# A change to a kernel

A Trainium2 kernel in Tile. Each change is traced through the code before it is run; then its result is given, and at the end why.

## The inputs

From the reference program:

~~~python
D_MODEL = 1024
BATCH = 1
SEQ = 512
DEPTH = 1
DEC_BATCH = 8
DEC_SEQ = 4
PAST_LEN = 256
PAGE_SIZE = 128
D_CONV = 512
CONV_WIDTH = 3
N_HEADS = 8
HEAD_DIM = 64
D_ATTN = N_HEADS * HEAD_DIM
Q_BLOCK = 128
N_GROUPS = 4
EXPERTS_PER_GROUP = 4
N_EXPERTS = N_GROUPS * EXPERTS_PER_GROUP
TOP_K = 2
D_EXPERT = 512
LN_EPS = 1e-5
DEEPNORM_ALPHA = (2 * DEPTH) ** 0.25
DEEPNORM_BETA = (8 * DEPTH) ** -0.25
N_IN = 3 * D_CONV + 3 * D_ATTN + N_HEADS + 2 * D_MODEL
SPLIT_POINTS = (D_CONV, 2 * D_CONV, 3 * D_CONV,
                3 * D_CONV + D_ATTN, 3 * D_CONV + 2 * D_ATTN, 3 * D_CONV + 3 * D_ATTN,
                3 * D_CONV + 3 * D_ATTN + N_HEADS, 3 * D_CONV + 3 * D_ATTN + N_HEADS + D_MODEL)
kernel_name = 'hybrid_conv_fox_hmoe_decode_step'
_drawn_inputs = setup_inputs
def setup_inputs(seed: int = 0) -> dict:
    key = jax.random.key(seed)
    ks = jax.random.split(key, 24)
    n_pages = PAST_LEN // PAGE_SIZE
    n_used = DEC_BATCH * n_pages
    n_pool = n_used + (n_used + 3) // 4
    f32 = jnp.float32
    nrm = lambda k, shape, s: jax.random.normal(k, shape, f32) * s
    page_table = jax.random.permutation(ks[0], n_pool)[:n_used].reshape(DEC_BATCH, n_pages).astype(jnp.int32)
    return {
        'x_prompt': nrm(ks[1], (BATCH, SEQ, D_MODEL), 1.0),
        'x_sample': nrm(ks[2], (DEC_BATCH, DEC_SEQ, D_MODEL), 1.0),
        'cache_k': nrm(ks[3], (DEPTH, n_pool, PAGE_SIZE, N_HEADS, HEAD_DIM), 1.0),
        'cache_v': nrm(ks[4], (DEPTH, n_pool, PAGE_SIZE, N_HEADS, HEAD_DIM), 1.0),
        'cache_logf': jax.nn.log_sigmoid(3.0 + nrm(ks[5], (DEPTH, n_pool, PAGE_SIZE, N_HEADS), 1.0)),
        'state_conv': nrm(ks[6], (DEPTH, DEC_BATCH, CONV_WIDTH - 1, D_CONV), 0.5),
        'page_table': page_table,
        'w_in': nrm(ks[7], (DEPTH, D_MODEL, N_IN), D_MODEL ** -0.5),
        'b_f': 3.0 + nrm(ks[8], (DEPTH, N_HEADS), 0.5),
        'conv_w': nrm(ks[9], (DEPTH, CONV_WIDTH, D_CONV), 0.5),
        'w_conv_out': nrm(ks[10], (DEPTH, D_CONV, D_MODEL), D_CONV ** -0.5),
        'w_attn_out': nrm(ks[11], (DEPTH, D_ATTN, D_MODEL), D_ATTN ** -0.5),
        'w_o': nrm(ks[12], (DEPTH, D_MODEL, D_MODEL), DEEPNORM_BETA * D_MODEL ** -0.5),
        'ln1_g': 1.0 + nrm(ks[13], (DEPTH, D_MODEL), 0.05),
        'ln1_b': nrm(ks[14], (DEPTH, D_MODEL), 0.02),
        'w_group': nrm(ks[15], (DEPTH, D_MODEL, N_GROUPS), D_MODEL ** -0.5),
        'w_router': nrm(ks[16], (DEPTH, D_MODEL, N_EXPERTS), D_MODEL ** -0.5),
        'w1': nrm(ks[17], (DEPTH, N_EXPERTS, D_MODEL, D_EXPERT), D_MODEL ** -0.5),
        'w3': nrm(ks[18], (DEPTH, N_EXPERTS, D_MODEL, D_EXPERT), D_MODEL ** -0.5),
        'w2': nrm(ks[19], (DEPTH, N_EXPERTS, D_EXPERT, D_MODEL), DEEPNORM_BETA * D_EXPERT ** -0.5),
        'ln2_g': 1.0 + nrm(ks[20], (DEPTH, D_MODEL), 0.05),
        'ln2_b': nrm(ks[21], (DEPTH, D_MODEL), 0.02),
    }
def setup_inputs(seed=0):
    import zlib
    import numpy as np
    out = dict(_drawn_inputs(seed))
    spreads = {}
    factors = {'cache_logf': 4.753, 'ln2_b': 2.755}
    for name, (base, spread) in spreads.items():
        noise = np.random.default_rng([zlib.crc32(name.encode()), seed]).standard_normal(out[name].shape)
        drawn = base * np.exp(spread * noise) if base else spread * noise
        out[name] = __import__('jax').numpy.asarray(drawn.astype(out[name].dtype))
    for name, factor in factors.items():
        out[name] = (out[name] * factor).astype(out[name].dtype)
    return out
~~~

## The kernel

This version passes the check below. Parts that the changes do not touch are left out, as marked.

~~~python
from contextlib import ExitStack
import concourse.bass as bass
import concourse.tile as tile
from concourse import mybir
from concourse._compat import with_exitstack
from concourse.masks import make_identity
import concourse._compat as _compat
def _quiet(msg, *args, **kwargs):
    kwargs.pop("level", None)
_compat.warn_once_per_call_stack = _quiet
_compat.log.warn_once_per_call_stack = _quiet
F32 = mybir.dt.float32
# ... lines 13 to 20 left out
D = 1024
NPR = 512
NSM = 32
T = NPR + NSM
HT = T // 2
NT = 5
# ... lines 27 to 39 left out
NRB = 2
NPRE = 6
UN0 = 2
SB = 3
NE0 = 2
TAIL = """add01 mean0- square0- add11 mean1- square1- add20 add21 mean2- square2- inverse0- factor0p norm_pool0-
gain1- inverse1- copy30 copy31 factor1p gain_pool0- gain2- mean3- square3- factor2v offset2- out2s offset_pool0-
copy40 copy41 gain3- mean4- scale1- square4- factor3v offset3- out0s out3s
offset_pool1- out1a gain4- factor4v offset_half40 offset_half41"""
WB = 4
KC = 2
ORDER = (4, 0, 1, 2, 3)
RING = ["pre"] * NPRE + ["rawb"] * NRB + ["raw"] * 2 + ["half"] * 6
LAG = 2
MID = 4
FIRST = (1, 2, 3, 0, 4)
# ... lines 56 to 61 stand in the diff
QK0 = 5
QK1 = 4
WX = 1
WU = 1
# ... lines 66 to 73 stand in the diff
ZPE = (3, 4)
AHEAD = 5
THR0 = 16
YB = 2
NXG = 3
VW = 260
LATE = (15, 16, 17)
ACTU = (13, 14)
C_XC, C_BG, C_CG, C_Q, C_K, C_V, C_FG, C_GA, C_GB = 0, 512, 1024, 1536, 2048, 2560, 3072, 3080, 4104
@with_exitstack
def layer_kernel(ctx: ExitStack, tc: tile.TileContext, i_, o_):
    nc = tc.nc
    mm = nc.tensor.matmul
    x_p = i_["x_prompt"].rearrange("a s d -> (a s) d")
    x_s = i_["x_sample"].rearrange("a s d -> (a s) d")
    ck_rows = i_["cache_k"].rearrange("l n p h d -> (l n p) (h d)")
# ... lines 90 to 114 left out
    def rows_of(t):
        return 128 if t < 4 else NSM
    x1d = tc.dram_tile([T, D], F32, name="x1d")
    acc = tc.dram_tile([T, D], F32, name="acc")
    cdr = tc.dram_tile([NH, NPR], F32, name="cdr")
    const = ctx.enter_context(tc.tile_pool(name="const", bufs=1))
    base_p = ctx.enter_context(tc.tile_pool(name="basep", bufs=1))
    psum = ctx.enter_context(tc.tile_pool(name="psum", bufs=1, space=PSUM))
    ph1 = ExitStack()
    p1 = ph1.enter_context(tc.tile_pool(name="p1", bufs=1))
# ... lines 125 to 130 left out
    def ps_mm(name):
        return psum.tile([128, 2, 512], F32, name=name, tag="mm", bufs=2)
    def ps_s(name):
        return psum.tile([128, 512], F32, name=name, tag="s", bufs=2)
    def ps_t(name):
        return psum.tile([128, 4, 128], F32, name=name, tag="t", bufs=1)
    def ps_o(name):
        return psum.tile([128, 4, 128], F32, name=name, tag="o", bufs=1)
    def split(src, shape, name, eng=None, rnd=None):
        h = base_p.tile(shape, F32R, name=name + "h", tag="wh", bufs=WB)
        l = base_p.tile(shape, F32R, name=name + "l", tag="wl", bufs=WB)
        if rnd:
            rnd.tensor_copy(h, src)
        else:
            nc.scalar.activation(h, src, AF.Copy)
        (eng or nc.vector).tensor_sub(l, src, h.bitcast(F32))
        return h, l
    def mm3(out, ah, al, bh, bl, first, last):
        mm(out, al, bh, start=first, stop=False)
        mm(out, ah, bl, start=False, stop=False)
# ... lines 151 to 159 stand in the diff
        return p1.tile(shape or [128, 4, T], dt, name=name, tag="f8", bufs=5)
    def raw_tile(name, w=256):
        return base_p.tile([128, 8, w], F32, name=name, tag="raw", bufs=2)
    def raw_in(c0, name, w=256):
        r = raw_tile(name, w)
        raw_ins.append(nc.sync.dma_start(r, w_in[:, :, c0:c0 + w]))
        return r
    raw_ins = []
    xa = [f8(f"xa{a}", shape=[128, 2, D]) for a in range(3)]
    def x_in(t):
        n = rows_of(t)
        nc.sync.dma_start(xa[t // 2][:n, t % 2], x_p[t * 128:(t + 1) * 128, :] if t < 4 else x_s)
    x_in(0)
    rv = [raw_tile("wv0", VW)]
    for a in range(2):
        nc.sync.dma_start(rv[0][:, 4 * a:4 * a + 4], w_in[:, 4 * a:4 * a + 4, C_V:C_V + VW])
# ... lines 176 to 179 left out
    rv.append(raw_in(C_V + VW, "wv1", VW))
    bfb = pa.tile([128, NH], F32, name="bfb")
    nc.gpsimd.dma_start(bfb, i_["b_f"].to_broadcast([128, NH]))
    cw = p1.tile([128, 3, 4], F32, name="cw")
    nc.gpsimd.dma_start(cw, i_["conv_w"].rearrange("l j (f p) -> p (l j) f", p=128),
                        allow_slow_non_contiguous=True)
    st_sb = p1.tile([16, 512], F32, name="st_sb", tag="stsb")
    nc.gpsimd.dma_start(st_sb, st_rows)
    ptb = pa.tile([128, 16], I32, name="ptb")
    nc.gpsimd.dma_start(ptb, ptab.rearrange("n j -> (n j)").unsqueeze(0).to_broadcast([128, 16]))
# ... lines 190 to 214 left out
    smp = pa.tile([128, 8, NSM], F32, name="smp")
    sel = const.tile([128, NSM], F32, name="sel")
    halves = [(0, slice(0, HT)), (1, slice(HT, T))]
    def sample_rows(name, smp, w_of, n, part):
        pm = ps_mm(name)
# ... lines 220 to 225 left out
        mm(pm[:NSM, 1, :n], sel, part[:, :n], start=True, stop=True)
        return pm[:NSM, 1, :n]
# ... lines 228 to 232 left out
    for un in range(2):
        hl = []
        cuts = VCUT if un == 0 else (0, 3, 6, 8)
        for a, b in zip(cuts, cuts[1:]):
            with ExitStack() as st:
                if un or a:
                    for i in x0[1::2]:
                        st.enter_context(tc.issue_after(i.ins))
                hl.append(split(rv[un][:, a:b], [128, b - a, VW], "wv",
# ... lines 242 to 245 left out
        for t in (range(NT) if un == 0 else (4, 0, 1, 2, 3)):
            n = rows_of(t)
            if (un, t) == (0, 1):
                with tc.issue_after(xs[1][-1].ins):
                    nc.vector.tensor_reduce(sel, ident.rearrange("p (c j) -> p j c", c=4), axis=AX, op=ALU.add)
            if un == 0 and t + 1 < NT and t:
                xs.append(x_feat(t + 1))
                x0 = xs[min(t + 1, XW)]
            if t < 4:
                pm = ps_mm("pv")
                ts = slice(t * 128, t * 128 + n)
                for k in range(8):
                    if (un, t, k) == (0, 0, XF):
                        xs.append(x_feat(1))
# ... lines 260 to 271 left out
    nc.gpsimd.dma_start(vs_o, v[:NSM, 4])
# ... lines 273 to 282 left out
    if WX:
        with tc.issue_after(ln_done.ins):
# ... lines 285 to 292 left out
    nc.gpsimd.dma_start(fs_o, lft[:NSM, 4])
    held = ExitStack()
    held.enter_context(tc.issue_after(xs[CW][-1].ins))
# ... lines 296 to 300 left out
    nc.gpsimd.affine_select(upto, ones[:, :128], pattern=[[1, 128]], compare_op=ALU.is_ge, fill=0.0,
                            base=0, channel_multiplier=-1)
    upto4 = pa.tile([NSM, NSM], F32, name="upto4")
    nc.gpsimd.affine_select(upto4.rearrange("p (n q) -> p n q", q=4),
                            upto[:NSM, :NSM].rearrange("p (n q) -> p n q", q=4), pattern=[[-4, 8], [0, 4]],
                            compare_op=ALU.is_ge, fill=0.0, base=0, channel_multiplier=1)
    cmask = pa.tile([128, 128], BF, name="cmask")
    nc.gpsimd.memset(cmask, 0.0)
    nc.gpsimd.affine_select(cmask, cmask, pattern=[[-1, 128]], compare_op=ALU.is_ge, fill=-BIG,
                            base=0, channel_multiplier=1)
    later = pa.tile([128, 128], F32, name="later")
    nc.gpsimd.affine_select(later, ones[:, :128], pattern=[[-1, 128]], compare_op=ALU.is_gt, fill=0.0,
                            base=0, channel_multiplier=1)
    before = const.tile([128, 128], BF, name="before")
    nc.gpsimd.affine_select(before, ones[:, :128], pattern=[[1, 128]], compare_op=ALU.is_gt, fill=0.0,
                            base=0, channel_multiplier=-1)
    rsel = pa.tile([NH, 4, NH, 4], F32, name="rsel")
    nc.gpsimd.affine_select(rsel, ones[:NH, :128].rearrange("p (a b c) -> p a b c", a=4, b=NH),
                            pattern=[[0, 4], [1, NH], [0, 4]], compare_op=ALU.is_equal, fill=0.0,
                            base=0, channel_multiplier=-1)
    prow = const.tile([128, 1], I32, name="prow")
    nc.gpsimd.iota(prow, pattern=[[0, 1]], base=0, channel_multiplier=1)
    pcol = const.tile([128, 1], F32, name="pcol")
    nc.vector.tensor_copy(pcol, prow)
    slot = const.tile([128, CAP], BF, name="slot")
    nc.gpsimd.iota(slot, pattern=[[1, CAP]], base=1, channel_multiplier=0,
# ... lines 327 to 332 left out
    coln = p1.tile([128, 2, 8, 4], F32, name="coln", tag="trc", bufs=2)
    nc.gpsimd.iota(coln[:, 0], pattern=[[1, 8], [0, 4]], base=0, channel_multiplier=0,
                   allow_small_or_imprecise_dtypes=True)
    nc.gpsimd.iota(coln[:, 1], pattern=[[0, 8], [1, 4]], base=0, channel_multiplier=0,
                   allow_small_or_imprecise_dtypes=True)
    smask = pa.tile([128, 2, 32], BF, name="smask")
    for g in range(2):
        a = p1.tile([128, 32], F32, name="sma", tag="tra", bufs=2)
        b = p1.tile([128, 32], F32, name="smb", tag="trb", bufs=2)
# ... lines 342 to 351 left out
    def page(rows, x, slot_):
        nc.gpsimd.indirect_dma_start(out=pages[slot_ // 4][:, slot_ % 4], out_offset=None, in_=rows,
# ... lines 354 to 356 left out
    def proj_steps(wh, wl, box, name="pj"):
        pm = ps_mm(name)
# ... lines 359 to 365 left out
        box.append(pm[:, :, :HT])
# ... lines 367 to 384 left out
    stT = p1.tile([128, 4, 16], F32, name="stT")
    ych, ycl = f8("ych", F32R), f8("ycl", F32R)
    ctl = p1.tile([128, 4, 2 + 16], F32, name="ctl")
    def conv_steps():
        for un in range(2):
# ... lines 390 to 393 left out
            for c in range(2):
# ... lines 395 to 397 left out
                cg = p1.tile([128, T], F32, name="cg", tag="tra", bufs=2)
# ... lines 399 to 403 left out
                U = p1.tile([128, 2 + NPR + 48], F32, name="U", tag="trb", bufs=2)
                Us = U[:, 2 + NPR:].rearrange("p (n r) -> p n r", r=6)
# ... lines 406 to 408 left out
                nc.vector.tensor_mul(U[:, 2 + HT:2 + NPR], cg[:, HT:NPR], pm[:, 1, :NPR - HT])
                nc.vector.tensor_mul(Us[:, :, 2:6], cg[:, NPR:].rearrange("p (n q) -> p n q", q=4),
                                     pm[:, 1, NPR - HT:].rearrange("p (n q) -> p n q", q=4))
                V = p1.tile([128, T], F32, name="V", tag="trc", bufs=2)
                Vs = V[:, NPR:].rearrange("p (n q) -> p n q", q=4)
                nc.vector.tensor_scalar(V[:, :NPR], U[:, 0:NPR], cw[:, 0, f:f + 1], None, op0=ALU.mult)
                nc.vector.tensor_scalar(Vs, Us[:, :, 0:4], cw[:, 0, f:f + 1], None, op0=ALU.mult)
                for j in (1, 2):
                    nc.vector.scalar_tensor_tensor(V[:, :NPR], U[:, j:j + NPR], cw[:, j, f:f + 1], V[:, :NPR],
# ... lines 418 to 420 left out
                nc.vector.tensor_copy(ctl[:, f, 0:2], U[:, NPR:NPR + 2])
                nc.vector.tensor_copy(ctl[:, f, 2:].rearrange("p (n r) -> p n r", r=2), Us[:, :, 4:6])
                vs.append(V)
# ... lines 424 to 444 left out
    for t in range(3):
        mm(cpv[:, (t + 1) * NH:32], ones[:, :128], lft[:, t].unsqueeze(1).to_broadcast([128, 3 - t, NH]),
# ... lines 447 to 449 left out
    esb = pa.tile([NH, NSM], F32, name="esb")
    cpo = ps_o("cpo").rearrange("p a b -> p (a b)")
    mm(cpo[:NH, :NSM], lft[:NSM, 4], upto4, start=True, stop=True)
    nc.vector.tensor_copy(esb, cpo[:NH, :NSM])
    es = esb.rearrange("p (n q) -> p n q", q=4)
    nege = pa.tile([NH, NSM], F32, name="nege")
# ... lines 456 to 464 left out
    cc = p1.tile([NH, NPR], F32, name="cc", tag="stsb")
# ... lines 466 to 475 left out
    def scores(pr, i):
        if i == 0:
            ckbs[pr] = pa.tile([128, 2, NPR], F32, name="ckb", tag="ckb", bufs=2)
            for hh in range(2):
                nc.gpsimd.dma_start(ckbs[pr][:, hh], cdr[2 * pr + hh:2 * pr + hh + 1, :].to_broadcast([128, NPR]))
        if i == 1:
            h_ = base_p.tile([128, 2, NPR], F32R, name="qkh", tag="wh", bufs=WB)
            l_ = base_p.tile([128, 2, NPR], F32R, name="qkl", tag="wl", bufs=WB)
            for a, src in enumerate((qT, kT)):
                nc.scalar.activation(h_[:, a], src[:, pr, :NPR], AF.Copy)
                nc.vector.tensor_sub(l_[:, a], src[:, pr, :NPR], h_[:, a].bitcast(F32))
# ... lines 487 to 490 left out
        for hh in range(2):
            rs = slice(64 * hh, 64 * hh + 64)
            S = ps_s("S")
# ... lines 494 to 510 left out
            out.append(pp)
# ... lines 512 to 515 left out
    def weights_t(i, pp):
        ptp = ps_mm("ptp")
        for hh in range(2):
            for j in range(i + 1):
                nc.tensor.transpose(ptp[:, hh, j * 128:(j + 1) * 128], pp[hh][:, j * 128:(j + 1) * 128], ident)
        pt = pa.tile([128, 2, 512], F32, name="at_pt", tag="at_pt", bufs=2)
        n = 128 * (i + 1)
        nc.scalar.activation(pt[:, :, :n], ptp[:, :, :n], AF.Copy)
        return pt
    def values(pr, i, pt):
        po = (ps_t if i % 2 else ps_o)("po")[:, 0]
        for j in range(i + 1):
            for hh in range(2):
                h = 2 * pr + hh
                mm(po[64 * hh:64 * hh + 64], v[:, j, h * HD:(h + 1) * HD], pt[:, hh, j * 128:(j + 1) * 128],
                   start=j == 0, stop=j == i, skip_group_check=True)
        nc.scalar.activation(OT[:, pr, i * 128:(i + 1) * 128], po, AF.Copy)
    jobs = [(pr, i) for pr in range(4) for i in range(4)]
    pp = scores(*jobs[0])
    for x, (pr, i) in enumerate(jobs):
        if x == 13:
# ... lines 537 to 542 stand in the diff
        run(rest, 1)
        values(pr, i, pt)
        pp = nxt
    lps = ps_t("lps")
    lpv = lps.rearrange("p a b -> p (a b)")[:, :128].rearrange("p (h x) -> p h x", h=NH)
    for h in range(NH):
        nc.tensor.transpose(lpv[:, h], lg[:, :, h], ident[:16, :16])
    lt = pa.tile([128, 16, NH], F32, name="lt", tag="lt")
    nc.vector.tensor_copy(lt.rearrange("p x h -> p h x"), lpv)
    run(rest, 1)
    dps = ps_o("dps")
    lt0, lt1 = (lt[:, 8 * j:8 * j + 8].rearrange("p x h -> p (x h)") for j in range(2))
    mm(dps[:, 0, 64:], later, lt1, start=True, stop=True)
    mm(dps[:, 0, :64], later, lt0, start=True, stop=False)
    mm(dps[:, 0, :64], ones[:, :128], lt1, start=False, stop=True)
    dd = pa.tile([128, 2, 64], F32, name="dd", tag="dd")
    nc.vector.tensor_copy(dd, dps[:, 0].rearrange("p (a b) -> p a b", a=2))
    for g in range(2):
        tg = NPR + 16 * g
# ... lines 562 to 570 left out
        for n in range(4):
            nc.vector.tensor_mul(eqr[:, n], rsel[:, n],
                                 es[:, 4 * g + n:4 * g + n + 1, :].to_broadcast([NH, NH, 4]))
        eqf = eqr.rearrange("p a b c -> p (a b c)")
        dde = pa.tile([128, 2, 32, 4], F32, name="dde", tag="dde")
        for j in range(2):
            nc.vector.tensor_copy(dde[:, j], dd[:, j, 32 * g:32 * g + 32].unsqueeze(2).to_broadcast([128, 32, 4]))
        run(rest, 2)
        S = ps_s("Ss")
        mm(S[:, 256:288], eqf, ones[:NH, :32], start=True, stop=False)
        mm(S[:, 256:288], rsel.rearrange("p a b c -> p (a b c)"), nege, start=False, stop=False)
        for pr in range(4):
            mm(S[:, 256:288], qbd[:, pr].rearrange("p a b -> p (a b)"), kT[:, pr, NPR:], start=False, stop=False)
# ... lines 584 to 611 left out
        nc.tensor.transpose(ptp[:NSM, 2], pp[:, 256:288], ident)
        pt = pa.tile([128, 3, 128], F32, name="spt", tag="at_pt", bufs=2)
        nc.vector.tensor_copy(pt[:, :2], ptp[:, :2])
        nc.vector.tensor_copy(pt[:NSM, 2], ptp[:NSM, 2])
# ... lines 616 to 624 left out
        mm(po, pt[:NSM, 2], v[:NSM, 4], start=False, stop=True, skip_group_check=True)
# ... lines 626 to 653 left out
    cpo = p1.tile([2, 512], F32, name="cpo", tag="tra", bufs=2)
# ... lines 655 to 659 left out
    cso = p1.tile([16, 512], F32, name="cso", tag="tra", bufs=2)
# ... lines 661 to 675 left out
    def raw_load(src, name):
# ... lines 677 to 686 left out
        if ring["n"] in LATE:
            with tc.issue_after(first.ins):
                ld = nc.gpsimd.dma_start(r, src)
        elif ring["n"] in ACTU:
            with tc.issue_after(last_x1.ins):
                ld = nc.sync.dma_start(r, src)
        else:
            with ExitStack() as st:
                if ring["n"] > NPRE:
                    st.enter_context(tc.issue_after(x_load.ins))
                ld = nc.sync.dma_start(r, src)
        loads.append(ld)
        if ring["n"] > THR0:
            tc.add_manual_dep(ld.ins, loads[-1 - AHEAD].ins.name,
# ... lines 701 to 705 left out
    def branch(w_out, c_gate, sh, sl, first):
        late = []
        def output(f, e, wh, wl, c):
            m = mix[f // 4][:, f % 4]
            py = ps_mm("py")
# ... lines 711 to 719 left out
        for un in range(4):
# ... lines 721 to 723 left out
            if len(ring["e"]) < NPRE and (un >= UN0 or not first):
                with tc.issue_after(raw_ins[-1].ins):
                    ring["e"].append(raw_load(units[len(ring["e"])], "we"))
            for c in range(2):
# ... lines 728 to 730 left out
                e = p1.tile([128, T], F32, name="sg", tag=("tra", "trb", "trc")[f % 3], bufs=2)
# ... lines 732 to 735 left out
                late.append((f, e, wh, wl, c))
# ... lines 737 to 742 left out
    for f in range(4):
        with ExitStack() as st:
            if HOLDO:
                st.enter_context(tc.issue_after(ko_last.ins))
                st.enter_context(tc.issue_after(cso_last.ins))
# ... lines 748 to 758 left out
    p2 = ctx.enter_context(tc.tile_pool(name="p2", bufs=1))
    msm = p2.tile([128, 8, NSM], F32, name="msm", tag="soh", bufs=2)
    for a in range(2):
        nc.vector.tensor_copy(msm[:, 4 * a:4 * a + 4], mix[a][:, :, NPR:])
    rbig = halves_of("rbig", [128, 2, D])
    xgs = []
    for b in range(NXG):
        xgs.append(p2.tile([128, D], F32, name=f"xg{b}"))
# ... lines 767 to 771 left out
    x_load = nc.sync.dma_start(rsm[:NSM], x_s)
    def lnw(i, w):
        for a, nm_ in enumerate((f"ln{i}_g", f"ln{i}_b")):
            nc.sync.dma_start(w[a], i_[nm_].to_broadcast([128, D]))
# ... lines 776 to 778 left out
    for a in range(2):
        nc.gpsimd.tensor_mul(wr3[:, a, :, :NR], wrr,
                             gb[:, a].unsqueeze(2).to_broadcast([128, 8, NR]))
# ... lines 782 to 784 left out
    def bc(ap, k):
        return ap.unsqueeze(len(ap.shape)).to_broadcast(list(ap.shape) + [k])
# ... lines 787 to 789 left out
    nc.vector.tensor_copy(tokc[:, :, 0], pcol.to_broadcast([128, NT]))
# ... lines 791 to 795 left out
    nc.gpsimd.affine_select(thr, thr, pattern=[[-1, 4], [1, 4]], compare_op=ALU.is_ge, fill=-2.0e-38,
                            base=0, channel_multiplier=0)
# ... lines 798 to 804 left out
        nc.vector.bn_aggr(m[:, 0:2], stt[:n, t])
        i = nc.vector.tensor_scalar(m[:, 2:3], m[:, 1:2], EPS, None, op0=ALU.add)
        nc.scalar.activation(m[:, 2:3], m[:, 2:3], AF.Sqrt)
        nc.vector.reciprocal(m[:, 3:4], m[:, 2:3])
        return m, i
    warm = p2.tile([128, 1], F32, name="warm")
    nc.vector.memset(warm, 1.0)
    def warm_sqrt():
        nc.scalar.activation(warm, warm, AF.Sqrt)
    warm_sqrt()
    lgt = small("lgt", [NT, NR])
    rank = small("rank", [NT, NR])
    goh = small("goh", [NT, NG])
    asb = small("asb", [NT, NG, EG], BF)
    lpart = p2.tile([128, NT, 128], F32, name="lpart", tag="xgl", bufs=1)
    for a in (lgt, rank, goh, asb):
# ... lines 821 to 832 stand in the diff
        for k in range(4):
            mm(pl[32 * k:32 * k + 32, :m], wr3[:, 0, 4 * n + k], zT[:, k, :m], start=True, stop=True,
               skip_group_check=True)
# ... lines 836 to 843 stand in the diff
        dv = p2.tile([128, 5, 4, 4], F32, name="dv", tag="dv", bufs=2)
        l5 = lg_.rearrange("p (r j) -> p r j", j=4)
        nc.vector.tensor_sub(dv[:m], l5.unsqueeze(2).to_broadcast([m, 5, 4, 4]),
                             l5.unsqueeze(3).to_broadcast([m, 5, 4, 4]))
        nc.vector.tensor_tensor(dv[:m], dv[:m], thr[:m].unsqueeze(1).to_broadcast([m, 5, 4, 4]), op=ALU.is_gt)
        nc.vector.tensor_reduce(rank[:m, x].rearrange("p (r i) -> p r i", i=4), dv[:m], axis=AX, op=ALU.add)
        nc.vector.tensor_single_scalar(goh[:m, x], rank[:m, x, :NG], 0.0, op=ALU.is_equal)
        nc.vector.scalar_tensor_tensor(asb[:m, x], rank[:m, x, NG:].rearrange("p (g e) -> p g e", g=NG), 1.0,
                                       goh[:m, x].unsqueeze(2).to_broadcast([m, NG, EG]),
                                       op0=ALU.is_le, op1=ALU.mult)
        if x < NT - 1:
# ... lines 855 to 861 stand in the diff
        sc = mvs[:m, t]
        x1 = p2.tile([128, D], F32, name="x1", tag="y", bufs=YB)
        if x < NT - 1:
            nc.scalar.activation(x1[:m], res[t][:m], AF.Identity, bias=sc[:, 4:5], scale=sc[:, 3:4])
            nc.vector.tensor_mul(x1[:m], x1[:m], ln_g[:m])
            nc.gpsimd.tensor_add(x1[:m], x1[:m], ln_b[:m])
        else:
            for a in range(2):
                cs = slice(512 * a, 512 * a + 512)
                with tc.issue_after((cm_last if a else agg_last).ins):
                    nc.vector.scalar_tensor_tensor(x1[:m, cs], res[t][:m, cs], sc[:, 0:1], ln_g[:m, cs],
                                                   op0=ALU.subtract, op1=ALU.mult)
                if a == 0:
                    nc.scalar.activation(x1[:m, cs], x1[:m, cs], AF.Copy, scale=sc[:, 3:4])
                    nc.gpsimd.tensor_add(x1[:m, cs], x1[:m, cs], ln_b[:m, cs])
                else:
                    with tc.issue_after(sums_last[-1].ins):
                        nc.vector.scalar_tensor_tensor(x1[:m, cs], x1[:m, cs], sc[:, 3:4], ln_b[:m, cs],
                                                       op0=ALU.mult, op1=ALU.add)
# ... lines 881 to 890 stand in the diff
        cs = slice(n * 512, (n + 1) * 512)
        hl = []
        for a in range(2):
            raw = raw_o[2 * n + a]
            for b in range(2):
                hl.append(split(raw[:, 2 * b:2 * b + 2], [128, 2, 512], "wo"))
        for x in (FIRST if n == 0 else range(NT)):
            t = order[x]
            if (n, x) == (0, 3):
                ones2 = p2.tile([128, 128], F32, name="ones2", tag="soh", bufs=2)
                nc.gpsimd.memset(ones2, 1.0)
                wsum = p2.tile([128, 2, 32], F32, name="wsum", tag="dv", bufs=2)
                nc.vector.tensor_reduce(wsum, wr3.rearrange("p a k j -> p a j k"), axis=AX, op=ALU.add)
                pcb = ps_s("pcb")
                mm(pcb[:, :64], ones2, wsum.rearrange("p a j -> p (a j)"), start=True, stop=True)
                nc.vector.tensor_copy(cb.rearrange("p a j -> p (a j)"), pcb[:, :64])
            m = rows_of(t)
            if t < 4:
                pm = ps_mm("po")
# ... lines 910 to 922 left out
                sc, agg_last = ln_scale(m, t)
                cm = p2.tile([128, NR], F32, name="cm", tag="cm", bufs=2)
                nc.vector.scalar_tensor_tensor(sc[:, 4:5], sc[:, 0:1], -1.0, sc[:, 3:4], op0=ALU.mult, op1=ALU.mult)
                cm_last = nc.vector.scalar_tensor_tensor(cm[:m], cb[:m, 0, :NR], sc[:, 4:5], cb[:m, 1, :NR], op0=ALU.mult,
                                               op1=ALU.add)
            if todo:
                todo.pop()()
            todo.append(lambda x=x, n=n: parts_of(x, n))
            if n == 1:
                def both(x=x, cm=cm):
                    parts_of(x, 1, cm)
                    if x < NT - 1:
                        ln1_out(x)
                todo[-1] = both
    todo.pop()()
    last_x1 = ln1_out(NT - 1)
# ... lines 939 to 944 stand in the diff
    gat = small("gat", [NE])
    gix = small("gix", [NE], I32)
    onehot = {}
    def onehots(e):
        oh = p2.tile([128, NT, CAP], BF, name="soh", tag="soh", bufs=2)
        nc.vector.tensor_tensor(oh, slot.unsqueeze(1).to_broadcast([128, NT, CAP]), bc(pos[:, :, e], CAP),
                                op=ALU.is_equal)
        onehot[e] = oh
        return oh
    def to_index(e, me):
        return nc.vector.tensor_scalar(gix[:CAP, e:e + 1], me, FAR, None, op0=ALU.add)
    def place(e):
        pmt = ps_s("pmt")
        oh = onehots(e)
        for x in range(NT):
            mm(pmt[:CAP, :5], oh[:, x], mv[:, x, e], start=x == 0, stop=x == NT - 1)
# ... lines 961 to 963 left out
        nc.vector.tensor_reduce(gat[:CAP, e:e + 1], pmt[:CAP, 2:5], axis=AX, op=ALU.add)
    def gather(e):
        return nc.gpsimd.indirect_dma_start(out=xgs[e % NXG][:CAP], out_offset=None, in_=x1d,
                                     in_offset=bass.IndirectOffsetOnAxis(ap=gix[:CAP, e:e + 1], axis=0),
                                     bounds_check=T - 1, oob_is_err=False)
    def place_early(e):
        oh = onehots(e)
        pm0 = ps_s("pm0")
        for x in range(NT):
            mm(pm0[:CAP, :1], oh[:, x], tokh[:, x:x + 1], start=x == 0, stop=x == NT - 1)
        return to_index(e, pm0[:CAP, :1]), gather(e)
    def gates_early(e):
        oh = onehot[e]
        pg0 = ps_s("pg0")
        for x in range(NT):
            mm(pg0[:CAP, :3], oh[:, x], mv[:, x, e, 2:5], start=x == 0, stop=x == NT - 1)
# ... lines 980 to 988 stand in the diff
    oh2 = small("oh2", [NT, NE])
    nc.vector.scalar_tensor_tensor(oh1, rank[:, :, NG:], 0.0, asf, op0=ALU.is_equal, op1=ALU.mult)
    nc.vector.tensor_sub(oh2, asf, oh1)
    pick = p2.tile([128, NT, NE], F32, name="pick", tag="dv", bufs=2)
    m1, m2, gm = small("m1", [NT]), small("m2", [NT]), small("gm", [NT])
    nc.vector.tensor_mul(pick, oh1, el)
    nc.vector.tensor_reduce(m1, pick, axis=AX, op=ALU.add)
    nc.vector.tensor_mul(pick, oh2, el)
    nc.vector.tensor_reduce(m2, pick, axis=AX, op=ALU.add)
    ge = small("ge", [NT, 4])
    nc.vector.tensor_mul(ge, goh, gl)
    nc.vector.tensor_reduce(gm, ge, axis=AX, op=ALU.add)
    nc.vector.tensor_sub(ge, gl, bc(gm, 4))
    nc.scalar.activation(ge, ge, AF.Exp)
    pg = small("pg", [NT])
    nc.vector.tensor_reduce(pg, ge, axis=AX, op=ALU.add)
# ... lines 1005 to 1016 left out
    nc.vector.tensor_mul(wb, wa, w2e)
    gt = small("gt", [NT, NE])
    gr = p2.tile([128, NT, NE], F32, name="gr", tag="dv", bufs=2)
    nc.vector.tensor_mul(gt, oh1, bc(wa, NE))
    nc.vector.tensor_mul(gr, oh2, bc(wb, NE))
    nc.vector.tensor_add(gt, gt, gr)
    mv = small("mv5", [NT, NE, 5], BF)
    nc.vector.tensor_copy(mv[:, :, :, 0:2], tokc.unsqueeze(2).to_broadcast([128, NT, NE, 2]))
    nc.vector.tensor_copy(mv[:, :, :, 2], gt)
    nc.vector.tensor_sub(gr, gt, mv[:, :, :, 2])
    nc.vector.tensor_copy(mv[:, :, :, 3], gr)
    nc.vector.tensor_sub(gr, gr, mv[:, :, :, 3])
    nc.vector.tensor_copy(mv[:, :, :, 4], gr)
    over = small("over", [NT, NE])
    nc.vector.tensor_scalar(over, pos, float(CAP + 1), None, op0=ALU.is_ge)
    nc.vector.tensor_mul(over, over, gt)
    pmax = small("pmax", [1])
# ... lines 1034 to 1039 stand in the diff
    nc.vector.tensor_copy(flagi[:1], flag[:1])
    def pieces(raw, name):
        out = []
        for b in range(2):
            ring["p"] += 1
            pool = ring["p"] <= PE0 or (ring["p"] > P0 and ring["p"] % PM == 0)
            with ExitStack() as st:
                if not pool and ring["p"] <= 8:
                    st.enter_context(tc.issue_after(gix0.ins))
                out.append(split(raw[:, 2 * b:2 * b + 2], [128, 2, 512], name, nc.gpsimd if pool else None))
        return out
    def x_t(e):
        xh = p2.tile([128, 8, CAP], F32R, name="xgh", tag="xgh", bufs=1)
        xl = p2.tile([128, 8, CAP], F32R, name="xgl", tag="xgl", bufs=1)
        for q in range(2):
            pp = (ps_t if q == 0 else ps_o)("xgT")
            for k in range(4):
# ... lines 1057 to 1075 left out
    def h_t(su, tag=None):
# ... lines 1077 to 1085 left out
        h_done.append((nc.scalar.activation(hh, pp[:, :, :CAP], AF.Copy),
# ... lines 1087 to 1092 left out
    def down_mm(py, hl, hh, hl_, ks=range(4)):
        for k in ks:
            wh, wl = hl[k // 2]
            pe_last.append(mm3(py[:CAP], hh[:, k], hl_[:, k], wh[:, k % 2], wl[:, k % 2], k == 0, k == 3))
    def down_half(e, n, hh, hl_):
        hl = down_pieces(e, n)
        py = ps_s("py")
        down_mm(py, hl, hh, hl_)
        return py[:CAP]
    def down(e, hh, hl_):
# ... lines 1103 to 1106 left out
        nc.gpsimd.indirect_dma_start(out=acc, out_offset=bass.IndirectOffsetOnAxis(ap=gix[:CAP, e:e + 1], axis=0),
# ... lines 1108 to 1111 left out
    def onehots_t(e):
        if not ohT:
            ohT["all"] = pr_p.tile([CAP, KC, NT, 128], F32R, name="ohT", tag="pre", bufs=NPRE)
        ohp = psum.tile([CAP, NT, 128], BF, name="ohp", tag="o", bufs=1)
        for x in range(NT):
            nc.tensor.transpose(ohp[:, x], onehot[e][:, x], identb)
        ohT[e] = ohT["all"][:, e - E0]
        nc.vector.tensor_copy(ohT[e], ohp)
    def keep_half(e, n, py):
        cs = slice(n * 512, (n + 1) * 512)
        yh, yl = yhl[e][:, 0, cs], yhl[e][:, 1, cs]
        return (nc.scalar.activation(yh, py, AF.Copy, scale=gat[:CAP, e:e + 1]),
                nc.vector.scalar_tensor_tensor(yl, py, gat[:CAP, e:e + 1], yh.bitcast(F32), op0=ALU.mult,
                                               op1=ALU.subtract))
    def down_kept(e, hh, hl_):
        yhl[e] = p2.tile([CAP, 2, D], F32R, name="yhl", tag="rawb", bufs=NRB)
# ... lines 1128 to 1133 stand in the diff
        cur = nxt
        if e == NE - 1:
            ht = h_t(su)
        up(e, 0, pab, *cur)
        if e == 0:
            for a in range(2):
                gates_early(a)
            for a in range(2, NXG + 1):
                place(a)
                gather(a)
        if su is not None and e < NE - 1:
            ht = h_t(su)
        if e == NE - 1:
            (down if e - 1 < E0 else down_kept)(e - 1, *ht)
            for a in range(E0, NE - 1):
                onehots_t(a)
# ... lines 1150 to 1154 left out
            gather(e + 1 + NXG)
        if e == NE - 1:
            su = glu(pab)
            ht2 = h_t(su, "xgl")
            with tc.issue_after(h_done[-1][1].ins):
                onehots_t(e)
        if su is not None and e < NE - 1:
            (down if e - 1 < E0 else down_kept)(e - 1, *ht)
        if e < NE - 1:
            su = glu(pab)
        if e == NE // 2:
            top = nc.values_load(flagi[:1, 0:1], min_val=0, max_val=T)
    zt = []
    def z_load(x):
        t = order[x]
        if x % 2 == 0:
# ... lines 1171 to 1177 stand in the diff
            cs = slice(n * 512, (n + 1) * 512)
            mm(pz[x][n][:m], ohT[e][:, x, :m], yhl[e][:, 1, cs], start=e == E0, stop=False)
            pe_last.append(mm(pz[x][n][:m], ohT[e][:, x, :m], yhl[e][:, 0, cs], start=False,
                              stop=e == NE - 1 and x not in ZPE))
    pz = {}
    def z_bank(x):
        if x == 2:
            pz[x] = [(ps_t, ps_o)[n]("pz2").rearrange("p a b -> p (a b)") for n in range(2)]
        elif x == SB:
            pz[x] = [ps_s("pz3") for n in range(2)]
        else:
            p = ps_mm("pz")
            pz[x] = [p[:, n] for n in range(2)]
        for e in range(E0, NE - 1):
            z_part(x, e)
    for x in range(3):
# ... lines 1194 to 1256 left out
    rows = [Rows(t, zt[x // 2][:, x % 2], tc.keep_in_program_order) for x, t in enumerate(order)]
    e = NE - 1
    yhl[e] = p2.tile([CAP, 2, D], F32R, name="yhl", tag="rawb", bufs=NRB)
    py = ps_s("py")
    down_mm(py, down_pieces(e, 0), *ht2)
    keep_half(e, 0, py[:CAP])
    py = ps_s("py")
    with ExitStack() as st:
        for i in h_done[-1]:
            st.enter_context(tc.issue_after(i.ins))
# ... lines 1267 to 1271 left out
    for x in range(NE0):
        rows[x].add(0, pz[x])
    for i in keep_half(e, 1, py[:CAP]):
        tc.keep_in_program_order(i)
    with tc.issue_after(pe_last[-1].ins):
        for x in range(NE0, 3):
            z_part(x, e, (0,))
    with tc.issue_after(pe_last[-1].ins):
        for x in range(3):
            z_part(x, e, (1,))
    for x in (3, 4):
        with tc.issue_after(pe_last[-1].ins):
            z_bank(x)
            z_part(x, e)
        if x in ZPE:
            for n in range(2):
                mm(pz[x][n][:rows[x].m], ident[:rows[x].m, :rows[x].m], rows[x].half(n), start=False, stop=True)
    for a in TAIL.split():
        f, x, n = a[:-1].rstrip("0123456789"), int(a[len(a[:-1].rstrip("0123456789")):][0]), a[-1]
        r = rows[x]
        if f in ("add", "copy"):
            getattr(r, f)(int(n), pz[x])
        elif f == "offset_half":
            r.offset_half(int(n))
        elif f in ("factor", "out"):
            getattr(r, f)({"p": nc.gpsimd, "v": nc.vector, "s": nc.sync, "a": nc.scalar}[n])
        else:
            getattr(r, f)()
    with tc.If(top > CAP):
        for e in range(E0, NE):
            yo = p2.tile([CAP, D], F32, name="yo", tag="xgl", bufs=1)
            nc.vector.tensor_add(yo, yhl[e][:, 0].bitcast(F32), yhl[e][:, 1].bitcast(F32))
            nc.gpsimd.indirect_dma_start(out=acc, out_offset=bass.IndirectOffsetOnAxis(ap=gix[:CAP, e:e + 1], axis=0),
                                         in_=yo, in_offset=None, bounds_check=T - 1, oob_is_err=False,
                                         compute_op=ALU.add)
        govd = tc.dram_tile([NE, 128, NT], F32, name="govd")
        nc.sync.dma_start(govd.rearrange("e p t -> p t e"), over, allow_slow_non_contiguous=True)
        bo = halves_of("bo", [128, 2, D])
# ... lines 1310 to 1316 stand in the diff
            wup = []
            for w in (w1, w3):
                wt = halves_of("wt", [128, 1, 4, 512])
                for a in range(2):
                    nc.sync.dma_start(wt[a], w[:, bass.ds(e, 1), 4 * a:4 * a + 4])
                wup.append(wt)
            wdn = []
            for n in range(2):
                wt = base_p.tile([128, 1, 4, 512], F32, name="wt2", tag="raw", bufs=2)
                nc.sync.dma_start(wt, w2[:, bass.ds(e, 1), :, n * 512:(n + 1) * 512])
                wdn.append(wt)
            for t in range(NT):
                m = rows_of(t)
                xt = p2.tile([128, D], F32, name="xt", tag="xgl", bufs=1)
                nc.sync.dma_start(xt[:m], x1d[t * 128:t * 128 + m, :])
                xT = p2.tile([128, 8, 128], F32, name="xoT", tag="xgh", bufs=1)
# ... lines 1333 to 1338 left out
                pab = ps_mm("pabo")
# ... lines 1340 to 1350 left out
                for n in range(2):
                    cs = slice(n * 512, (n + 1) * 512)
                    py = ps_s("pyo")
                    for k in range(4):
                        mm(py[:m], hT[:, k, :m], wdn[n][:, 0, k], start=k == 0, stop=k == 3)
                    nc.vector.scalar_tensor_tensor(base[t][:m, cs], py[:m], gov[:m, order.index(t):order.index(t) + 1], base[t][:m, cs],
                                                   op0=ALU.mult, op1=ALU.add)
        for t in range(NT):
            r = Rows(t, base[t])
# ... lines 1360 to 1374 left out
def kernel(**inputs):
# ... lines 1376 to 1381 left out
    arrays, ins, outs = {}, {}, []
    for name in _INS:
        a = _np.ascontiguousarray(inputs[name])
        arrays[f"in_{name}_dram"] = a
        ins[name] = nc.dram_tensor(f"in_{name}_dram", a.shape, _mybir.dt.from_np(a.dtype), kind="ExternalInput").ap()
    for i, (shape, dtype) in enumerate(_OUTS):
        dt = _mybir.dt.from_np(_np.dtype(dtype))
        outs.append(nc.dram_tensor(f"out_{i}_dram", shape, dt, kind="ExternalOutput").ap())
    with _tile.TileContext(nc) as tc:
        layer_kernel(tc, ins, outs)
    r = _run(nc, [arrays], core_ids=[0])
    return tuple(r.results[0][f"out_{i}_dram"] for i in range(len(_OUTS)))
~~~

## The check

Each version is built for the chip and then run in the instruction-level simulator with its race detector on. The run must end, and the outputs must be finite and agree with the reference within bounds. A version can fail by a data race, a semaphore race, a deadlock, NaN or inf, wrong values, a read of memory that it has not written, or a refusal by the build. The simulator fills memory that was never written with NaN and refuses most reads of bytes that still belong to an earlier tile. Tile gives a tile its slot at its first write; tiles of one tag take their slots in the order in which the code first writes them, while other ready work may be reordered; a deadlock over slots is found when the kernel is built.

## Change 1, to the kernel above

~~~diff
--- before.py
+++ after.py
@@ -56,6 +56,8 @@
 WARM = 8
 HOLDO = 0
 WS = 1
+ZJOB = 2
+WK = (6, 4, 7, 5, 3, 12, 3)
 XF = 3
 VCUT = (0, 2, 5, 8)
 RV = (0,)
@@ -66,8 +68,6 @@
 XW = 3
 CW = 3
 X1Q = "gggaa"
-ACQ = "gggaa"
-AQ0 = 3
 PE0 = 2
 P0 = 1000
 PM = 2
@@ -151,9 +151,10 @@
         return mm(out, ah, bh, start=False, stop=last)
     onesb = const.tile([128, 128], BF, name="onesb")
     nc.vector.memset(onesb, 1.0)
-    wake = ps_s("wake")
-    for a in range(WARM):
-        mm(wake, onesb, onesb.unsqueeze(1).to_broadcast([128, 4, 128]), start=True, stop=True)
+    def keep_warm(out, n):
+        for a in range(n):
+            mm(out, onesb, onesb.unsqueeze(1).to_broadcast([128, 4, 128]), start=True, stop=True)
+    keep_warm(ps_s("wake"), WARM)
     ident = const.tile([128, 128], F32, name="ident")
     make_identity(nc, ident)
     def f8(name, dt=F32, shape=None):
@@ -537,6 +538,14 @@
             lg = pa.tile([16, PG, NH], F32, name="lg", tag="ckb", bufs=2)
             nc.gpsimd.indirect_dma_start(out=lg.rearrange("p a b -> p (a b)"), out_offset=None, in_=cf_rows,
                                          in_offset=bass.IndirectOffsetOnAxis(ap=pt16[:, 0:1], axis=0))
+        if x == ZJOB:
+            zero = p1.tile([128, 512], F32, name="zero", tag="stsb")
+            nc.gpsimd.memset(zero, 0.0)
+            for t in range(4):
+                nc.sync.dma_start(acc[t * 128:(t + 1) * 128, :].rearrange("p (a c) -> p a c", a=2),
+                                  zero.unsqueeze(1).to_broadcast([128, 2, 512]))
+            nc.sync.dma_start(acc[NPR:, :].rearrange("p (a c) -> p a c", a=2),
+                              zero[:NSM].unsqueeze(1).to_broadcast([NSM, 2, 512]))
         run(rest, 1)
         nxt = scores(*jobs[x + 1]) if x + 1 < len(jobs) else None
         pt = weights_t(i, pp)
@@ -821,12 +830,16 @@
         nc.gpsimd.memset(a, 0.0)
     pps = ps_s("pps")
     sums_last = []
+    wk = []
     def parts_of(x, n, cm=None):
         t = order[x]
         m = rows_of(t)
         pp = (ps_t if x % 2 == 0 else ps_o)("zT")
         for k in range(4):
             nc.tensor.transpose(pp[:, k, :m], res[t][:m, (4 * n + k) * 128:(4 * n + k + 1) * 128], ident[:m, :m])
+        if (x, n) == (NT - 1, 1):
+            wk.append(ps_mm("wake")[:, 0])
+            keep_warm(wk[0], WK[0])
         zT = p2.tile([128, 4, 128], F32, name="zT", tag=("hh", "hl")[x % 2], bufs=1)
         nc.scalar.activation(zT[:, :, :m], pp[:, :, :m], AF.Copy)
         pl = ps_s("pl")
@@ -836,8 +849,12 @@
         if n == 0:
             nc.vector.tensor_copy(lpart[:, x, :m], pl[:, :m])
             return
+        if x == NT - 1:
+            keep_warm(wk[0], WK[1])
         sums_last.append(nc.vector.tensor_add(lpart[:, x, :m], lpart[:, x, :m], pl[:, :m]))
         mm(pl[:m, 256:256 + NR], lpart[:, x, :m], sel[:, :NR], start=True, stop=True)
+        if x == NT - 1:
+            keep_warm(wk[0], WK[2])
         sc = mvs[:m, t]
         lg_ = lgt[:m, x]
         nc.vector.scalar_tensor_tensor(lg_, pl[:m, 256:256 + NR], sc[:, 3:4], cm[:m], op0=ALU.mult, op1=ALU.add)
@@ -855,7 +872,6 @@
             mm(pps[:, (x + 1) * NE:NT * NE],
                onesb, asb[:, x].rearrange("p g e -> p (g e)").unsqueeze(1).to_broadcast([128, NT - 1 - x, NE]),
                start=x == 0, stop=False, skip_group_check=True)
-    copies = []
     def ln1_out(x):
         t = order[x]
         m = rows_of(t)
@@ -881,10 +897,6 @@
         q = {"s": nc.sync, "a": nc.scalar, "g": nc.gpsimd}
         rows = slice(t * 128, t * 128 + m)
         w = q[X1Q[x]].dma_start(x1d[rows, :], x1[:m])
-        if x >= AQ0:
-            copies.append(lambda: q[ACQ[x]].dma_start(acc[rows, :], x1[:m]))
-        else:
-            q[ACQ[x]].dma_start(acc[rows, :], x1[:m])
         return w
     todo = []
     for n in range(2):
@@ -939,6 +951,7 @@
     flat = "p t e -> p (t e)"
     asf = asb.rearrange("p t g e -> p t (g e)")
     mm(pps[:, :NT * NE], before, asf.rearrange(flat), start=False, stop=True, skip_group_check=True)
+    keep_warm(wk[0], WK[3])
     pos = small("pos", [NT, NE], BF)
     nc.vector.scalar_tensor_tensor(pos.rearrange(flat), pps[:, :NT * NE], 1.0, asf.rearrange(flat),
                                    op0=ALU.add, op1=ALU.mult)
@@ -980,9 +993,7 @@
         nc.vector.tensor_reduce(gat[:CAP, e:e + 1], pg0[:CAP, :3], axis=AX, op=ALU.add)
     gix0, first = place_early(0)
     second = place_early(1)[1]
-    with tc.issue_after(second.ins), tc.issue_after(last_x1.ins):
-        for a in copies:
-            a()
+    keep_warm(wk[0], WK[4])
     gl = lgt[:, :, :NG]
     el = lgt[:, :, NG:]
     oh1 = small("oh1", [NT, NE])
@@ -1034,6 +1045,7 @@
     nc.vector.tensor_reduce(pmax, pos.rearrange(flat), axis=AX, op=ALU.max)
     pmT = ps_s("pmT")
     nc.tensor.transpose(pmT[:1, :128], pmax, ident)
+    keep_warm(wk[0], WK[5])
     flag = small("flag", [1])
     nc.vector.tensor_reduce(flag[:1], pmT[:1, :128], axis=AX, op=ALU.max)
     flagi = small("flagi", [1], I32)
@@ -1128,6 +1140,7 @@
         for n in range(2):
             keep_half(e, n, down_half(e, n, hh, hl_))
     nxt = x_t(0)
+    keep_warm(wk[0], WK[6])
     su = None
     for e in range(NE):
         pab = ps_mm("pab")
@@ -1171,7 +1184,8 @@
             zt.append(pr_p.tile([128, 2, D], F32, name="z", tag="pre", bufs=NPRE))
         m = rows_of(t)
         z = zt[-1][:m, x % 2]
-        nc.sync.dma_start(z, acc[t * 128:t * 128 + m, :])
+        nc.sync.dma_start(z, x1d[t * 128:t * 128 + m, :])
+        nc.gpsimd.dma_start(z, acc[t * 128:t * 128 + m, :], accum_op=ALU.add)
     def z_part(x, e, ns=(0, 1)):
         m = rows_of(order[x])
         for n in ns:
@@ -1310,7 +1324,8 @@
         base = [bo[t // 2][:, t % 2] for t in range(4)] + [xgs[0]]
         for t in range(NT):
             m = rows_of(t)
-            nc.sync.dma_start(base[t][:m], acc[t * 128:t * 128 + m, :])
+            nc.sync.dma_start(base[t][:m], x1d[t * 128:t * 128 + m, :])
+            nc.gpsimd.dma_start(base[t][:m], acc[t * 128:t * 128 + m, :], accum_op=ALU.add)
         with tc.For_i(0, NE, 1) as e:
             gov = p2.tile([128, NT], F32, name="gov")
             nc.sync.dma_start(gov.unsqueeze(1), govd[bass.ds(e, 1)].rearrange("e p t -> p e t"))
~~~

### Trace

1. The hunks in order.
 - Constants: `ZJOB`, `WK` (7 entries) added; `ACQ`, `AQ0` removed.
 - The warm-up loop becomes `keep_warm(out, n)`; the first call still uses a `ps_s("wake")` bank.
 - At job `x == 2`, `zero` (p1, tag `stsb`) is memset and five sync DMAs write it to `acc`.
 - In `parts_of`, `wk` holds half of a `mm`-tag PSUM tile, and three bursts of matmuls write it.
 - `copies` and the `acc` writes leave `ln1_out`, as does the later loop over `copies`.
 - Four more bursts follow: after the `pps` close, the early gathers, the `pmT` transpose and `x_t(0)`.
 - `z_load` and the overflow branch load `x1d` and then add `acc` with a gpsimd accumulating DMA.

2. Names. `for a in range(n): mm(out, onesb, ...)` sees `mm` and `onesb`, both defined earlier; `onesb` lives in `const`. The indices used are WK[0] to WK[6], all present. No printed line still reads `ACQ`, `AQ0` or `copies`. `first` still serves `raw_load`, and `second` has no remaining printed reader. `X1Q` and `q` still serve the `x1d` write.

3. Does `zero` fit its slot? `st_sb` is [16, 512] F32, `cc` is [8, 512] F32 and `zero` is [128, 512] F32: 2048 bytes per partition in each case. Fewer partitions still reserve their bytes on all 128, so the slot does not grow.

4. Could `zero` overwrite a live `cc`? There is one slot, in printed order `st_sb`, `cc`, `zero`. The memset takes the slot after every reader of `cc` has released it. `cc` is made ahead of `scores`, and `scores` reads the DRAM copy `cdr`, as in `cdr[2 * pr + hh:2 * pr + hh + 1, :]`. Lines 466 to 475, which hold the readers of `cc`, are left out; the printed jobs never name `cc`. The sync DMA then waits on the memset, whose predecessors are the `cc` readers and earlier gpsimd work. No printed predecessor needs a sync load queued after the zero DMAs, so no circle shows.

5. Coverage of `acc`. For t = 0 the DMA covers rows 0 to 127, t = 2 covers 256 to 383, t = 3 covers 384 to 511, and the last covers 512 to 543 with 32 partitions. The view `p (a c)` with a=2 gives c=512, so 2 x 512 = 1024 columns. The source shape [128, 2, 512] agrees. The repeated dimension is on the source; the Trainium skill's DMA page allows a source to repeat, and each destination element is named once. All 544 rows are written.

6. Is zeroing ordered before the expert adds? The adds are `nc.gpsimd.indirect_dma_start(out=acc, ...)`, on another queue. Both sides name the same `tc.dram_tile`, so the write after write is tracked and a completion wait is placed before the add is issued. Queue order plays no part. The removed copies carried the same kind of wait for x1; now the waits attach to the zero writes. Closed.

7. When does `zero` lose its bytes? The p1 space passes to p2 later, after the release of `zero`, and that release depends on all five DMA reads. A first p2 write over those bytes therefore waits for them.

8. The new `z`: 
`nc.sync.dma_start(z, x1d[...])`, then `nc.gpsimd.dma_start(z, acc[...], accum_op=ALU.add)`. Can the accumulate read `z` before the load lands? The same tile bytes are written by both, so the second waits on the first. The DMA page asks for that wait beside any accumulate, and says that accumulation must be issued from GpSimd, which it is; source and destination are both F32, so no cast. Readers of `z` come after the second write in trace order and wait on it.

9. Value by hand. For x = 0, 2 and 4 a row of `z` becomes x1 + (0 + the indirect adds traced before the load). Formerly it was x1 plus those adds. Only the order of rounding differs. `x1d` rows t*128 to t*128+m are written by `ln1_out` for every x and are never overwritten in the printed lines. The calls of `z_load` are partly left out, but they keep their places relative to the adds.

10. Overflow branch. Under `top > CAP` the yo adds go to `acc`, then each `base[t][:m]` receives x1d and the accumulate. `base[4]` is `xgs[0]`, of which 32 rows are used, and m is 32. The pair is ordered by the tile as in step 8. It stands ahead of the `For_i`, so each row is summed once.

11. Slots of tag `mm` for `wake`. There are two slots, each two banks. The final `todo.pop()()` runs `parts_of(4, 1)`; every `po` was traced before. `wake` takes a slot once an older tile's readers end. From there to `x_t(0)` the printed lines use `ps_s`, `ps_t` and `ps_o` only. At e = 0 `pab` takes the other slot; at e = 1 the next `pab` needs `wake` or the `pab` of e = 0 released, and the last writer of `wake` is the WK[6] burst, traced before the loop. No matmul in a burst waits on `pab`. No circle.

12. Is `wk[0]` set before use? For n = 0, x = 4, the test `(x, n) == (NT - 1, 1)` is false and the function returns before the later bursts. For n = 1, x = 4, the append precedes them. For x = 2, n = 1, no burst runs.

13. Do bursts harm an open group? `pps` stays open with `stop=False` when the bursts run. On the PSUM page, `first_mm` clears only the bank it writes, in the quadrants written. `wk[0]` is [128, 512] F32 = 2048 bytes, exactly one bank, in its own tile. `pps`, `pl`, `pm0`, `zT` and `pmT` lie in other tiles and banks. Nothing reads `wk[0]`, and its own matmuls overwrite in order on one engine, so no bank collision arises.

14. Legality of a burst: stationary bf16 [128, 128], moving [128, 4, 128] = 512 columns, output 512 F32 columns in PSUM. This meets the one-bank limit.

15. Removed ordering: the block `issue_after(second.ins)`, `issue_after(last_x1.ins)` covered only the copies. `x1` with tag `y` now has one DMA reader in place of two; its release still follows that `x1d` DMA, so the next `y` tile is safe.

16. Weighing: no printed fault remains. The riskiest new access is the accumulating `z` DMA, closed by both writes naming the same `z` tile, with `acc` tracked as one DRAM tile. Remaining doubt sits in the left-out readers of `cc` and places of `z_load`. The forecast is a pass.

Verdict before the run: it passes the check (chance of passing: 84 in 100).

### Result

The version passed the check.

## Why change 1 passed

A near version deadlocked:

~~~text
DeadlockException: Deadlock detected!
Tile x1_4869 (needed by I-4870, InstTensorScalarPtr from kernel.py::872) is waiting for a slot of tag 'y' of pool 'p2' (bufs=2); all of that tag's slots are held by x1_4782, x1_4822.
Tile weh_5063 (needed by I-5065, InstActivation from kernel.py::145) is waiting for a slot of tag 'wh' of pool 'basep' (bufs=4); all of that tag's slots are held by weh_4979, weh_4983, weh_4999, weh_5003.
Tile soh_5800 (needed by I-5801, InstTensorTensor from kernel.py::950) is waiting for a slot of tag 'soh' (without tag= or offset=, a tile's tag is its name) of pool 'p2' (bufs=2); all of that tag's slots are held by soh_5432, soh_5616.
[cut]
~~~

From that version to this one (the hunks that bear on the fault; 11 others are left out):

~~~diff
--- before.py
+++ after.py
@@ -67,6 +69,4 @@
 CW = 3
 X1Q = "gggaa"
-ACQ = "ggggg"
-AQ0 = 2
 PE0 = 2
 P0 = 1000
@@ -856,5 +873,4 @@
                onesb, asb[:, x].rearrange("p g e -> p (g e)").unsqueeze(1).to_broadcast([128, NT - 1 - x, NE]),
                start=x == 0, stop=False, skip_group_check=True)
-    copies = []
     def ln1_out(x):
         t = order[x]
@@ -882,8 +898,4 @@
         rows = slice(t * 128, t * 128 + m)
         w = q[X1Q[x]].dma_start(x1d[rows, :], x1[:m])
-        if x >= AQ0:
-            copies.append(lambda: q[ACQ[x]].dma_start(acc[rows, :], x1[:m]))
-        else:
-            q[ACQ[x]].dma_start(acc[rows, :], x1[:m])
         return w
     todo = []
@@ -981,7 +994,5 @@
     gix0, first = place_early(0)
     second = place_early(1)[1]
-    with tc.issue_after(second.ins), tc.issue_after(last_x1.ins):
-        for a in copies:
-            a()
+    keep_warm(wk[0], WK[4])
     gl = lgt[:, :, :NG]
     el = lgt[:, :, NG:]
~~~

The place most easily broken is tag `y`, with `YB = 2` slots for five `x1` tiles. In the near version, `if x >= AQ0` with `AQ0 = 2` put the `acc` writes for x = 2, 3 and 4 into `copies`, traced only after `last_x1 = ln1_out(NT - 1)` and inside `with tc.issue_after(second.ins), tc.issue_after(last_x1.ins):`. With `ACQ = "ggggg"` the copies are gpsimd DMAs while `last_x1` is a scalar one (`X1Q = "gggaa"`), so the edge that holds them is the one to `second`, a gpsimd gather that reads `x1d` and so waits for the x = 4 write. A tile is released after its last reader, so x = 2 and x = 3 held both slots while x = 4 needed one.

The message gives the tag and both holders: `x1_4869` waits, and `x1_4782` and `x1_4822` hold. Counted from the hunk at line 856, line 872 is the first `scalar_tensor_tensor` of the last trip, so the waiting tile is x = 4; the holders are x = 2 and 3, the only earlier tiles with a deferred reader. The `weh` and `soh` waits are likely consequences.

This version drops `copies`. The only DMA reading an `x1` is `w = q[X1Q[x]].dma_start(x1d[rows, :], x1[:m])`, inside `ln1_out` before the next tile is written, so no release depends on a later trip. The kernel before change 1 had `AQ0 = 3`: only x = 3 and x = 4 were deferred, which exactly fills two slots.

x1 now reaches the result by the load of `x1d` into `z`, to which the accumulating DMA adds an `acc` that was zeroed at `ZJOB`. The deciding rule, release after the last reader with two slots, comes from the code and the message.

The trace in hindsight. Step 15 closes the real risk: "one DMA reader in place of two". It misses that the deferral count against two slots was the danger, and step 16 ranks `z` above it.

Step 13 is false in "`pps` stays open with `stop=False` when the bursts run": only the `WK[0]` to `WK[2]` bursts, three of the seven, are traced while it is open; the other four are traced after the matmul with `stop=True`. Separate tiles still keep the banks apart.

Steps 4, 7 and 9 rest partly on left-out lines: the readers of `cc`, the closing of p1, the calls of `z_load`. The pass settles those doubts for the simulator; the chip is not run.

To carry over. When a change defers or removes readers of a rotating tile, count the tiles whose last reader waits for a later trip against `bufs`, and check whether that trip needs one of the slots.
